# A change to a kernel

A Trainium2 kernel in Tile. Each change is traced through the code before it is run; then its result is given, and at the end why.

## The inputs

From the reference program:

~~~python
D_MODEL = 1024
BATCH = 1
SEQ = 1024
DEPTH = 2
GRID_W = 64
CTX_LEN = 256
HEAD_DIM = 64
A_HEADS = 4
A_VDIM = 2 * HEAD_DIM
A_WIDTH = A_HEADS * A_VDIM
B_HEADS = 8
B_KV_HEADS = 2
B_REP = B_HEADS // B_KV_HEADS
B_WIDTH = B_HEADS * HEAD_DIM
A_Q_COLS = A_HEADS * 2 * HEAD_DIM
A_K_COLS = A_HEADS * 2 * HEAD_DIM
A_V_COLS = A_WIDTH
B_Q_COLS = B_HEADS * HEAD_DIM
B_K_COLS = B_KV_HEADS * HEAD_DIM
B_V_COLS = B_KV_HEADS * HEAD_DIM
IN_COLS = A_Q_COLS + A_K_COLS + A_V_COLS + B_Q_COLS + B_K_COLS + B_V_COLS
IN_SPLITS = (A_Q_COLS,
             A_Q_COLS + A_K_COLS,
             A_Q_COLS + A_K_COLS + A_V_COLS,
             A_Q_COLS + A_K_COLS + A_V_COLS + B_Q_COLS,
             A_Q_COLS + A_K_COLS + A_V_COLS + B_Q_COLS + B_K_COLS)
MIX_WIDTH = A_WIDTH + B_WIDTH
CONV_WIDTH = 3
MLP_HIDDEN = 4 * D_MODEL
ROPE_THETA = 10000.0
ROPE_FREQS = HEAD_DIM // 4
Q_BLOCK = 128
N_EVEN = (DEPTH + 1) // 2
N_ODD = DEPTH // 2
N_MOD = 6
EPS = 1e-6
def setup_inputs(seed: int = 0) -> dict:
    key = jax.random.key(seed)
    ks = jax.random.split(key, 20)
    f32 = jnp.float32
    nrm = lambda k, shp: jax.random.normal(k, shp, f32)
    d = D_MODEL
    return {
        "x": nrm(ks[0], (BATCH, SEQ, d)),
        "c": nrm(ks[1], (BATCH, d)),
        "ctx": nrm(ks[2], (BATCH, CTX_LEN, d)),
        "c_ctx": nrm(ks[3], (d,)),
        "ada_w": nrm(ks[4], (DEPTH, d, N_MOD * d)) * (0.5 * d ** -0.5),
        "ada_b": nrm(ks[5], (DEPTH, N_MOD * d)) * 0.02,
        "attn_w_in": nrm(ks[6], (N_EVEN, d, IN_COLS)) * d ** -0.5,
        "attn_w_out": nrm(ks[7], (N_EVEN, MIX_WIDTH, d)) * (MIX_WIDTH ** -0.5 * DEEPNORM_BETA),
        "diff_lambda": nrm(ks[8], (N_EVEN, 4, HEAD_DIM)) * 0.1,
        "diff_subln_g": 1.0 + 0.02 * nrm(ks[9], (N_EVEN, A_VDIM)),
        "q_norm_g": 1.0 + 0.02 * nrm(ks[10], (N_EVEN, HEAD_DIM)),
        "k_norm_g": 1.0 + 0.02 * nrm(ks[11], (N_EVEN, HEAD_DIM)),
        "conv_w_in": nrm(ks[12], (N_ODD, d, 3 * d)) * d ** -0.5,
        "conv_w": nrm(ks[13], (N_ODD, CONV_WIDTH, d)) * CONV_WIDTH ** -0.5,
        "conv_b": nrm(ks[14], (N_ODD, d)) * 0.02,
        "conv_w_out": nrm(ks[15], (N_ODD, d, d)) * (d ** -0.5 * DEEPNORM_BETA),
        "mlp_w1": nrm(ks[16], (DEPTH, d, MLP_HIDDEN)) * d ** -0.5,
        "mlp_w2": nrm(ks[17], (DEPTH, MLP_HIDDEN, d)) * (MLP_HIDDEN ** -0.5 * DEEPNORM_BETA),
        "ln_g": 1.0 + 0.02 * nrm(ks[18], (DEPTH, 2, d)),
        "ln_b": 0.02 * nrm(ks[19], (DEPTH, 2, d)),
    }
def setup_inputs(seed=0):
    import zlib
    import numpy as np
    out = dict(_drawn_inputs(seed))
    spreads = {}
    factors = {'ctx': 6.614,
     'c_ctx': 3.755,
     'ada_b': 2.836,
     'diff_lambda': 8.0,
     'diff_subln_g': 46.993,
     'q_norm_g': 8.0,
     'k_norm_g': 22.656,
     'conv_b': 24.162}
    for name, (base, spread) in spreads.items():
        noise = np.random.default_rng([zlib.crc32(name.encode()), seed]).standard_normal(out[name].shape)
        drawn = base * np.exp(spread * noise) if base else spread * noise
        out[name] = __import__('jax').numpy.asarray(drawn.astype(out[name].dtype))
    for name, factor in factors.items():
        out[name] = (out[name] * factor).astype(out[name].dtype)
    return out
~~~

## The kernel

This version passes the check below. Parts that the changes do not touch are left out, as marked.

~~~python
import concourse.bass as bass
import concourse.tile as tile
from concourse import mybir
F32 = mybir.dt.float32
F32R = mybir.dt.float32r
AF = mybir.ActivationFunctionType
ALU = mybir.AluOpType
AX = mybir.AxisListType
PSUM = bass.MemoryType.PSUM
P = 128
D = 1024
T = 1024
H2 = 512
NJ = D // P
NT = T // P
CTX = 256
NC = CTX // P
KT = NC + NT
KEYS = KT * P
HID = 4096
ALPHA = 4.0 ** 0.25
EPS = 1e-6
LAM_INIT = 0.8 - 0.6
GROUPS = ((0, 4), (4, 4), (8, 2))
# ... lines 25 to 38 left out
class Trunk:
    def __init__(self, tc, aps):
        self.tc = tc
        self.nc = tc.nc
        self.__dict__.update(aps)
    def pool(self, name, bufs=1, side=None, space=None):
        kw = dict(name=name, bufs=bufs, reuse_waits="tile")
        if side:
            kw["side"] = side
        if space is not None:
            kw["space"] = space
        return self.tc.tile_pool(**kw)
# ... lines 51 to 55 left out
    def sub(self, eng, out, a, hi):
        return eng.tensor_tensor(out=out, in0=a, in1=hi.bitcast(F32), op=ALU.subtract)
    def rsqrt(self, y, a, v_in, eps):
        nc = self.nc
        nc.scalar.activation(y, v_in, AF.Ln, bias=eps)
        nc.scalar.activation(y, y, AF.Exp, scale=-0.5)
# ... lines 62 to 65 left out
    def build(self):
        nc = self.nc
        nc.scalar.preload_act_table_set("natural_log_exp_and_others")
        with self.pool("const") as cp:
            self.cp = cp
            self.constants()
            with self.pool("one", space=PSUM) as op, self.pool("dram", space=bass.MemoryType.DRAM) as dp:
                self.op, self.dp = op, dp
                self.main()
    def main(self):
        qop = self.pool("qo", bufs=9, side="right")
        self.qo = qop.__enter__()
# ... lines 78 to 82 left out
        self.kvp.__exit__(None, None, None)
        self.small(None)
        with self.pool("gemm") as gp, self.pool("psg", space=PSUM) as pp:
            self.gp, self.pp = gp, pp
# ... lines 87 to 92 left out
            self.mlp(1, (3, None))
            self.hpg.__exit__(None, None, None)
            self.small(None)
    def small(self, name):
        if getattr(self, "upg", None):
            self.upg.__exit__(None, None, None)
            self.upg = None
# ... lines 100 to 106 stand in the diff
        return self.big.tile([P, D], dt, name=name, tag="big", bufs=10)
    def bt_rows(self, name):
        return [x for _ in range(NC + NT >> 1) for t in [self.bt(name)] for x in (t[:, 0:512], t[:, 512:1024])]
    def one(self):
        return self.op.tile([P, 512], F32, name="one", tag="one", bufs=2)
    def constants(self):
        nc, cp = self.nc, self.cp
        self.cols_t = cols = cp.tile([P, N_COLS], F32, name="cols")
        nc.sync.dma_start(out=cols, in_=self.cols)
        self.ident = cp.tile([P, P], F32, name="ident")
        nc.sync.dma_start(out=self.ident, in_=self.ident_d)
# ... lines 118 to 122 left out
        nc.scalar.activation(self.act, cols[:, 0:16], AF.Exp, scale=-1.0)
        nc.vector.tensor_scalar(out=self.act, in0=self.act, scalar1=1.0, scalar2=None, op0=ALU.add)
        nc.vector.reciprocal(out=self.act, in_=self.act)
        nc.vector.tensor_tensor(out=self.act, in0=self.act, in1=cols[:, 0:16], op=ALU.mult)
# ... lines 127 to 131 left out
        self.sdiv = cp.tile([P, P], F32, name="sdiv")
        nc.vector.memset(self.sdiv, 1.0 / P)
        self.sepsm = cp.tile([P, P], F32, name="sepsm")
# ... lines 135 to 137 left out
        self.nlam = cp.tile([P, 1], F32, name="nlam")
# ... lines 139 to 148 left out
        self.subg = cp.tile([P, 1], F32, name="subg")
# ... lines 150 to 153 left out
    def rows(self, bc, v, eng="V"):
        nc = self.nc
        for hh in range(2):
            pt = self.one()
# ... lines 158 to 166 left out
    def ada_dot(self, raw, bc, out, junk):
        self.nc.vector.scalar_tensor_tensor(out=junk, in0=raw, scalar=1.0, in1=bc, op0=ALU.mult, op1=ALU.mult,
                                            accum_out=out)
    def project(self):
        nc = self.nc
        cols = self.cols_t
        p1 = self.pool("p1")
        pl = p1.__enter__()
        pps = self.pool("ps1", space=PSUM)
        pp = pps.__enter__()
        def ps():
            return pp.tile([P, 512], F32, name="ps", tag="ps", bufs=6)
# ... lines 179 to 181 left out
        def wpiece(k, c0, n, lo_eng):
            raw = pl.tile([P, 512], F32, name="wraw", tag="wraw", bufs=2)
# ... lines 184 to 199 left out
        cc = self.cp.tile([P, NJ, 32], F32, name="condc")
# ... lines 201 to 204 left out
        wv, xs, raws = [], [], {}
# ... lines 206 to 250 left out
        ch = [self.qo.tile([P, 4, CTX], F32R, name=f"ch{j}", tag="qo") for j in range(2)]
        cl = [self.qo.tile([P, 4, CTX], F32R, name=f"cl{j}", tag="qo") for j in range(2)]
# ... lines 253 to 259 left out
        self.vA = self.bt_rows("vA")
# ... lines 261 to 264 left out
        self.kA = self.bt_rows("kA")
        self.kB = kv.tile([P, KT, P], F32, name="kB")
# ... lines 267 to 308 left out
        def headnorm(z, heads, zn):
            n = heads * 64
            sq = zn
# ... lines 312 to 325 left out
        def ada_some(n):
            for _ in range(n):
                if ada_left:
                    i = ada_left.pop(0)
                    raw = self.qo.tile([P, D], F32, name="adar", tag="qo")
# ... lines 331 to 338 left out
        tiles = list(range(NC, KT)) + list(range(NC))
# ... lines 340 to 347 left out
        def rest_b(t, z):
# ... lines 349 to 351 left out
            dst = self.kB[:, t, :] if t < NC else zn
            nc.vector.tensor_tensor(out=dst.rearrange("p (h d) -> p h d", h=2), in0=zn.rearrange("p (h d) -> p h d", h=2),
                                    in1=qkg[:, 1, :].unsqueeze(1).broadcast_to([P, 2, 64]), op=ALU.mult)
            if t >= NC:
                rope_to(zn, t - NC, 2, [(self.kB[:, t, :], 0, 128)], tmpk(), zn)
# ... lines 357 to 360 left out
        self.qA = [self.qo.tile([P, NT, P], F32, name=f"qA{h}", tag="qo") for h in range(4)]
        swept(list(range(NC, KT)), chunk(0, 512, nc.vector), 512, queries_a)
        swept(tiles, chunk(2048, 256, nc.vector), 256, rest_b)
        gain_table(0)
        self.qB = [self.qo.tile([P, NT, P], F32, name=f"qB{h}", tag="qo") for h in range(4)]
        wq = chunk(1536, 512, nc.gpsimd)
        for t, z in zip(range(2), groups([NC, NC + 1], wq, 512)):
            queries_b(t, z)
        self.at = Attention(self)
        for t in range(2, NT):
# ... lines 371 to 377 stand in the diff
        with self.pool("p2") as pl:
# ... lines 379 to 392 stand in the diff
        return self.gp.tile([P, H2], dt, name=name, tag="w", bufs=40)
    def ring(self, name, dt=F32):
        return self.gp.tile([P, T], dt, name=name, tag="a", bufs=6)
    def hl(self, name):
        t = self.ring(name, F32R)
        return t[:, 0:H2], t[:, H2:T]
    def hw(self, name):
        return self.wt(name, F32R), self.wt(name, F32R)
    def ht(self, name="H"):
        return [self.hp.tile([P, H2], F32R, name=name, tag="H", bufs=32) for _ in range(2)]
    def raw(self, name="raw"):
        return self.hp.tile([P, T], F32, name=name, tag="raw", bufs=5)
    def tmp(self):
        return self.ut("tmp")
    def weight(self, src, early=False, gate=None):
        nc = self.nc
        raw = self.bt("raw") if early else self.raw()
        nc.sync.dma_start(out=raw, in_=src)
        if gate is not None:
# ... lines 412 to 429 left out
    def centre(self, li, h):
# ... lines 431 to 433 left out
        mean = self.total(sums, H2)
        mb = self.ut("mb")
        self.nc.scalar.copy(out=mb, in_=mean)
        for j in range(NJ):
            a = self.acc[j, h]
            self.eng(NORM[li, h]["sub"][j]).tensor_tensor(out=a, in0=a, in1=mb, op=ALU.subtract)
    def split(self, src, lo_eng, to=None):
        hi, lo = to or (self.ut("hh", F32R), self.ut("hl", F32R))
        self.nc.scalar.copy(out=hi, in_=src)
        self.sub(lo_eng, lo, src, hi)
        return hi, lo
    def eng(self, c):
        return self.nc.gpsimd if c == "P" else self.nc.vector
    def gemm_out(self, w, hid, mod, gcol, norm=None, segs=HALVES, first=False, hook=None):
# ... lines 448 to 461 left out
        for o, n in segs:
            h, c = o // H2, slice(o % H2, o % H2 + n)
            sums = {}
            for j in range(NJ):
# ... lines 466 to 472 left out
                sq = self.ut("sq")[:, 0:n]
# ... lines 474 to 489 left out
        for s, (t, _) in enumerate(sums.values()):
            self.nc.tensor.matmul(ps, lhsT=self.odiv, rhs=t, start=s == 0, stop=s == len(sums) - 1)
        return ps
    def out_proj(self, bigp, qop):
# ... lines 494 to 497 left out
        for c in range(2):
            hid = {}
            for h in range(2):
                for k in range(4):
                    hid[k, h] = self.split(self.oT[c * 4 + k][:, h * H2:(h + 1) * H2], self.nc.vector,
                                           self.hl("hid") if h * 4 + k < 6 else None)
            if c == 1:
                bigp.__exit__(None, None, None)
                qop.__exit__(None, None, None)
                self.hpg = self.pool("hp", side="right")
                self.hp = self.hpg.__enter__()
            self.gemm_out(ws[c], hid, self.m0, 16, (0, (self.m0, 3)) if c == 1 else None, SEGMENTS[0] if c == 1 else HALVES,
                          hook=self.hook(0, c == 1))
    def hook(self, li, last):
        return {(2, 0): lambda: self.centre(li, 1)} if last else {(5, 1): lambda: self.centre(li, 0)}
    def acc_init(self):
        nc = self.nc
        for j in range(NJ):
            for h in range(2):
# ... lines 517 to 531 stand in the diff
        li, nxt = norm
        def L(key):
            return NORM[li, h][key]
        g = cols[:, C_LNG + li * 8:C_LNG + li * 8 + 8]
        b = cols[:, C_LNB + li * 8:C_LNB + li * 8 + 8]
        ag = self.aln[:, li * 8:li * 8 + 8]
        ab = self.aln[:, 32 + li * 8:32 + li * 8 + 8]
        if nxt is not None and h == 0 and c.start == 0:
            m, s0 = nxt
            gb = self.gb = self.cp.tile([P, 16], F32, name=f"gb{li}")
            sc = m[:, (s0 + 1) * 8:(s0 + 2) * 8]
            nc.vector.scalar_tensor_tensor(out=gb[:, 0:8], in0=sc, scalar=1.0, in1=g, op0=ALU.add, op1=ALU.mult)
            nc.vector.scalar_tensor_tensor(out=gb[:, 8:16], in0=sc, scalar=1.0, in1=b, op0=ALU.add, op1=ALU.mult)
            nc.vector.tensor_tensor(out=gb[:, 8:16], in0=gb[:, 8:16], in1=m[:, s0 * 8:s0 * 8 + 8], op=ALU.add)
        gb = getattr(self, "gb", None)
        var = self.total(sums, n)
        y, a = self.ut("y")[:, 0:n], self.ut("a")[:, 0:n]
        self.rsqrt(y, a, var, self.eps)
        for j in range(NJ):
            acc = self.acc[j, h][:, c]
            if nxt is None and L('hi')[j] == "D":
# ... lines 553 to 555 left out
                t0 = h * H2 + c.start
# ... lines 557 to 559 left out
            if nxt is None:
# ... lines 561 to 566 left out
                t0 = h * H2 + c.start
# ... lines 568 to 577 left out
            hi, lo = [t[:, c] for t in self.h[j, h]]
# ... lines 579 to 583 left out
                self.eng(L("hi")[j]).tensor_copy(out=hi, in_=x)
# ... lines 585 to 588 left out
        self.nc.scalar.activation(acc, acc, AF.Identity, bias=ab[:, j:j + 1], scale=ag[:, j:j + 1])
# ... lines 590 to 652 left out
    def combine(self, k):
        nc = self.nc
        gb = self.gb
        x = {}
        for kk in (k, k + 4):
            for h in range(2):
                x[kk - k, h] = self.tmp()
                nc.scalar.activation(x[kk - k, h], self.acc[kk, h], AF.Identity, bias=gb[:, 8 + kk:9 + kk], scale=gb[:, kk:kk + 1])
        t1 = self.tmp()
        nc.vector.tensor_tensor(out=t1, in0=x[0, 1], in1=x[0, 0], op=ALU.subtract)
        t3, t2, t4 = x[0, 1], x[4, 1], x[4, 0]
        nc.vector.tensor_tensor(out=t3, in0=x[4, 1], in1=x[0, 1], op=ALU.subtract)
        nc.vector.tensor_tensor(out=t2, in0=x[4, 1], in1=t1, op=ALU.subtract)
        nc.vector.tensor_tensor(out=t4, in0=x[4, 0], in1=t2, op=ALU.subtract)
        for i, (n, t) in enumerate(((2, t2), (3, t3), (1, t1), (4, t4))):
            if n == 3:
                hl = self.ht("T3")
            else:
                hl = self.hw(f"T{n}")
            self.split(t, self.eng('VPVP'[i]), hl)
            self.h[f"T{n}", k] = hl
    def quarters(self, srcs, done, between=None):
        nc = self.nc
        raws = []
        for src in srcs:
# ... lines 678 to 682 left out
        s1, s2 = s[:, 0:H2], s[:, H2:T]
# ... lines 684 to 694 left out
        ps3, p22 = both(raws[1])
# ... lines 696 to 710 left out
        nc.scalar.copy(out=c11, in_=x)
# ... lines 712 to 716 left out
        nc.scalar.copy(out=c12, in_=x)
        y = product(ps1, lambda k: h["T1", k])
        c22 = self.tmp()
        nc.scalar.copy(out=c22, in_=y)
# ... lines 721 to 733 left out
        q, parts, bparts, ps = {}, {}, {}, {}
        add, sub = ALU.add, ALU.subtract
        slots = [0]
# ... lines 737 to 768 left out
        def ahead(n):
            x, p = seq[n]
            if n == 0:
                for pp in pairs:
                    load("a11", pp)
                for pp in pairs:
                    load("a21", pp)
                    load("a22", pp)
            if x == 6:
                load("a12", p)
            if x == 4:
                load("a22", p, "a22r")
            if p % 2 == 0:
                make_b(x, p // 2)
            make_a(x, p)
# ... lines 784 to 831 left out
    def conv(self):
        nc = self.nc
        cols = self.cols_t
# ... lines 835 to 842 left out
        def convolve(j, u):
            y = [self.tmp() for _ in range(2)]
            w = [cols[:, C_CW + i * 8 + j:C_CW + i * 8 + j + 1] for i in range(3)]
            def add(o, i, c):
                nc.vector.scalar_tensor_tensor(out=o, in0=i, scalar=w[c], in1=o, op0=ALU.mult, op1=ALU.add)
# ... lines 848 to 856 left out
        def first(x, h):
            ps = self.gemm_in(ws[x], h * H2)
            if 8 <= x < 16:
                keep(x, h, ps)
            elif x >= 16:
                t = z[x - 8, h]
                nc.vector.tensor_tensor(out=t, in0=ps, in1=t, op=ALU.mult)
            elif (x, "y") in z:
                y = z[x, "y"][h]
                nc.vector.tensor_tensor(out=y, in0=ps, in1=y, op=ALU.mult)
                self.leave(y, x, h)
            else:
                keep(x, h, ps)
# ... lines 870 to 895 left out
        for j in range(2, NJ, 2):
            def values(i, h, c, src):
                kept(c, src)
                z[8 + j + i, h] = c
            def products(i, h, c, src):
                times(src, z[8 + j + i, h], c)
                z[16 + j + i, h] = c
            def gates(i, h, c, src):
                times(src, y[i][h], c)
                self.leave(c, j + i, h)
            self.quarters([self.cw_in[8 + j], self.cw_in[9 + j]], values)
            self.quarters([self.cw_in[16 + j], self.cw_in[17 + j]], products)
            y = [convolve(j + i, [z[16 + j + i, h] for h in range(2)]) for i in range(2)]
            self.quarters([self.cw_in[j], self.cw_in[j + 1]], gates)
        self.small("x")
        self.gq = []
        self.dense_out(self.cw_out, self.m1, 16, (2, (self.m1, 3)))
# ... lines 913 to 1082 stand in the diff
        self.at, self.t, self.nc, self.one = at, t, t.nc, t.one
        self.ones = at.pl.tile([P, 64], F32, name="ones")
        t.nc.gpsimd.memset(self.ones, 1.0)
        self.q, self.q2, self.k = {}, {}, {}
# ... lines 1087 to 1164 stand in the diff
            self.pv[j] = self.pp.tile([P, 512], F32, name="pv", tag="pv", bufs=1)
        pt = self.pt.pop((j, kt))
        for s in range(2):
            nc.tensor.matmul(self.pv[j][s * 64:(s + 1) * 64, :], lhsT=t.vB[:, kt, g * 64:(g + 1) * 64], rhs=pt[:, s, :],
                             start=kt == 0, stop=kt == KT - 1, tile_position=(0, s * 64))
    def finish(self, j):
# ... lines 1171 to 1222 stand in the diff
def _layout(x, c, ctx, c_ctx, ada_w, ada_b, attn_w_in, attn_w_out, diff_lambda, diff_subln_g, q_norm_g, k_norm_g,
            conv_w_in, conv_w, conv_b, conv_w_out, mlp_w1, mlp_w2, ln_g, ln_b):
    import numpy as np
    def a(v):
        return np.asarray(v)
    def cols(v):
        return a(v).reshape(-1, P).T
# ... lines 1230 to 1233 left out
    tok = np.arange(T)
    pos = np.stack([tok // 64, tok % 64], axis=-1).astype(f)
# ... lines 1236 to 1238 left out
    ct = np.stack([cos, cos], axis=2).reshape(T, 64)
    st = np.stack([-sin, sin], axis=2).reshape(T, 64)
    rope = np.stack([ct, st]).reshape(2, NT, P, 64).transpose(2, 0, 1, 3).reshape(P, 2 * NT * 64)
    packed = np.concatenate([cols(c), cols(c_ctx), cols(ada_b), cols(ln_g), cols(ln_b), cols(conv_w), cols(conv_b),
                             cols(diff_subln_g)], axis=1)
    arrays = dict(
        xT=a(x)[0].T, ctxT=a(ctx)[0].T, cols=packed, adaT=a(ada_w).transpose(0, 2, 1), w_in=a(attn_w_in)[0],
        w_out=a(attn_w_out)[0], lam=a(diff_lambda).reshape(1, 256),
# ... lines 1247 to 1252 left out
def kernel(**inputs):
# ... lines 1254 to 1258 left out
    aps = {n: nc.dram_tensor(f"in_{n}", v.shape, F32, kind="ExternalInput").ap() for n, v in arrays.items()}
    aps["out"] = nc.dram_tensor("out_0", (D, T), F32, kind="ExternalOutput").ap()
# ... lines 1261 to 1264 left out
~~~

## The check

Each version is built for the chip and then run in the instruction-level simulator with its race detector on. The run must end, and the outputs must be finite and agree with the reference within bounds. A version can fail by a data race, a semaphore race, a deadlock, NaN or inf, wrong values, a read of memory that it has not written, or a refusal by the build. The simulator fills memory that was never written with NaN and refuses most reads of bytes that still belong to an earlier tile. Tile gives a tile its slot at its first write; tiles of one tag take their slots in the order in which the code first writes them, while other ready work may be reordered; a deadlock over slots is found when the kernel is built.

## Change 1, to the kernel above

~~~diff
--- before.py
+++ after.py
@@ -100,7 +100,7 @@
         if name:
             self.upg = self.pool(name)
             self.up = self.upg.__enter__()
-            self.nu = dict(u=23, x=11, v=11)[name]
+            self.nu = dict(u=27, x=11, v=11)[name]
     def ut(self, name, dt=F32):
         return self.up.tile([P, 512], dt, name=name, tag="u", bufs=self.nu)
     def bt(self, name, dt=F32):
@@ -371,7 +371,9 @@
             z = groups([NC + t], wq, 512, [self.one()] if t == NT - 1 else None)[0]
             queries_b(t, z)
             if t == 3:
-                self.at.units[0].prepare()
+                for s, g in ((0, 0), (0, 1), (0, 2), (1, 0), (1, 1), (1, 2)):
+                    self.at.keys(0, s, g)
+                self.at.queries(0, 0)
         pps.__exit__(None, None, None)
         p1.__exit__(None, None, None)
     def attend(self):
@@ -379,14 +381,6 @@
             self.oT = []
             self.at.pl = pl
             self.at.build()
-    def rsqrt0(self, y, a, v):
-        nc = self.nc
-        nc.scalar.activation(y, v, AF.Ln)
-        nc.scalar.activation(y, y, AF.Exp, scale=-0.5)
-        nc.scalar.activation(a, y, AF.Square)
-        nc.vector.tensor_tensor(out=a, in0=a, in1=v, op=ALU.mult)
-        nc.vector.tensor_scalar(out=a, in0=a, scalar1=-0.5, scalar2=1.5, op0=ALU.mult, op1=ALU.add)
-        nc.vector.tensor_tensor(out=y, in0=y, in1=a, op=ALU.mult)
     def ps(self):
         return self.pp.tile([P, H2], F32, name="ps", tag="ps", bufs=6)
     def wt(self, name, dt=F32):
@@ -517,15 +511,11 @@
                 a = self.acc[j, h] = self.wt("acc")
                 nc.sync.dma_start(out=a, in_=self.xT[j * P:(j + 1) * P, h * H2:(h + 1) * H2])
                 nc.vector.tensor_scalar(out=a, in0=a, scalar1=ALPHA, scalar2=None, op0=ALU.mult)
-    def first_weights(self):
-        raws = [self.bt("wfr") for _ in range(2)]
-        self.w_first = []
-        for k in range(4):
-            raw = raws.pop(0) if raws else self.bt("wfr")
-            hi, lo = [self.bt(n, F32R) for n in ("wfh", "wfl")]
-            self.nc.sync.dma_start(out=raw, in_=self.w_out[k * P:(k + 1) * P, :])
-            self.split(raw, self.nc.vector, (hi, lo))
-            self.w_first.append([(hi[:, f * P:(f + 1) * P], lo[:, f * P:(f + 1) * P]) for f in range(NJ)])
+    def first_weights(self, k):
+        raw, hi, lo = self.bt("wfr"), self.bt("wfh", F32R), self.bt("wfl", F32R)
+        self.nc.sync.dma_start(out=raw, in_=self.w_out[k * P:(k + 1) * P, :])
+        self.split(raw, self.nc.vector, (hi, lo))
+        self.w_first.append([(hi[:, f * P:(f + 1) * P], lo[:, f * P:(f + 1) * P]) for f in range(NJ)])
     def layer_norm(self, norm, h, c, n, sums):
         nc = self.nc
         cols = self.cols_t
@@ -913,170 +903,178 @@
 class Attention:
     def __init__(self, tr):
         self.t, self.nc, self.one = tr, tr.nc, tr.one
-        self.units = [UnitA(self, h, b) for h in range(4) for b in range(4)]
-    def kstack(self, src):
+        self.k, self.q, self.e, self.s, self.mx, self.sm, self.tr, self.pt = {}, {}, {}, {}, {}, {}, {}, {}
+    def keys(self, h, s, g):
         t, nc = self.t, self.nc
-        pieces = []
-        for g0, gn in GROUPS:
-            k1, k2 = t.ut("k1", F32R), t.ut("k2", F32R)
-            tr = self.one()
-            for i in range(gn):
-                nc.tensor.transpose(tr[0:64, i * P:(i + 1) * P], src[g0 + i], t.ident)
-            n = gn * P
-            nc.scalar.copy(out=k1[0:64, 0:n], in_=tr[0:64, 0:n])
-            t.sub(nc.vector, k2[0:64, 0:n], tr[0:64, 0:n], k1[0:64, 0:n])
-            for k in (k1, k2):
-                nc.sync.dma_start(out=k[64:128, 0:n].bitcast(F32), in_=k[0:64, 0:n].bitcast(F32))
-            pieces.append((k1, k2))
-        return pieces
-    def qstack(self, src, t0):
+        g0, gn = GROUPS[g]
+        n = gn * P
+        if g == 2 and s == 1:
+            full = self.k[h, 2]
+        else:
+            full = [t.ut(f"k{i}", F32R) for i in (1, 2)]
+            if g == 2:
+                self.k[h, 2] = full
+        c = slice(n, 2 * n) if g == 2 and s == 1 else slice(0, n)
+        k1, k2 = [x[:, c] for x in full]
+        self.k.setdefault((h, "m", s), []).append((k1, k2))
+        tr = self.one()
+        for i in range(gn):
+            nc.tensor.transpose(tr[0:64, i * P:(i + 1) * P], t.kA[g0 + i][:, h * P + s * 64:h * P + s * 64 + 64], t.ident)
+        nc.scalar.copy(out=k1[0:64, :], in_=tr[0:64, 0:n])
+        t.sub(nc.vector, k2[0:64, :], tr[0:64, 0:n], k1[0:64, :])
+        for k in (k1, k2):
+            nc.sync.dma_start(out=k[64:128, :].bitcast(F32), in_=k[0:64, :].bitcast(F32))
+    def queries(self, h, b):
         t, nc = self.t, self.nc
-        q = [t.ut(f"q{s}", F32R) for s in range(2)]
+        q = self.q[h, b] = [t.ut(f"q{s}", F32R) for s in range(2)]
         tr = self.one()
         for i in range(4):
-            nc.tensor.transpose(tr[:, i * P:(i + 1) * P], src[:, t0 + i, :], t.ident)
+            nc.tensor.transpose(tr[:, i * P:(i + 1) * P], t.qA[h][:, b * 4 + i, :], t.ident)
         for s in range(2):
             r, o = slice(s * 64, s * 64 + 64), slice(64 - s * 64, 128 - s * 64)
             nc.scalar.activation(q[s][r, :], tr[r, :], AF.Copy, scale=0.125)
             nc.vector.scalar_tensor_tensor(out=q[s][o, :], in0=tr[r, :], scalar=0.125,
                                            in1=q[s][r, :].bitcast(F32), op0=ALU.mult, op1=ALU.subtract)
-        return q
-    def softmax(self, q, c, k):
-        nc, pl = self.nc, self.pl
-        s = self.pp.tile([P, 1536], F32, name="s", tag="s", bufs=2)
-        for (g0, gn), (k1, k2) in zip(GROUPS, k):
+    def scores(self, n, m):
+        nc = self.nc
+        h, c = n // 8, slice(n % 4 * P, (n % 4 + 1) * P)
+        s = self.s[n, m] = self.pp.tile([P, 1536], F32, name="s", tag="s", bufs=2)
+        q = self.q[h, n % 8 // 4][m]
+        for (g0, gn), (k1, k2) in zip(GROUPS, self.k[h, "m", m]):
             o = s[:, g0 * P:(g0 + gn) * P]
-            nc.tensor.matmul(o, lhsT=q[:, c], rhs=k1[:, 0:gn * P], start=True, stop=False)
-            nc.tensor.matmul(o, lhsT=q[:, c], rhs=k2[:, 0:gn * P], start=False, stop=True)
-        mx = pl.tile([P, 1], F32, name="mx", bufs=4)
+            nc.tensor.matmul(o, lhsT=q[:, c], rhs=k1, start=True, stop=False)
+            nc.tensor.matmul(o, lhsT=q[:, c], rhs=k2, start=False, stop=True)
+        mx = self.mx[n, m] = self.pl.tile([P, 1], F32, name="mx", bufs=4)
         nc.vector.reduce_max(out=mx, in_=s[:, 0:KEYS], axis=AX.X, negate=True)
-        e = pl.tile([P, KEYS], F32, name="e", tag="e", bufs=6)
-        sm = pl.tile([P, 1], F32, name="sm", bufs=6)
-        nc.scalar.activation(e, s[:, 0:KEYS], AF.Exp, bias=mx, accum_out=sm)
-        return e, sm
-    def transposed(self, e, pt, i):
+    def exponentials(self, n, m):
+        e = self.e[n, m] = self.pl.tile([P, KEYS], F32, name="e", tag="e", bufs=7)
+        sm = self.sm[n, m] = self.s0[:, n:n + 1] if m == 0 else self.pl.tile([P, 1], F32, name="sm", bufs=4)
+        self.nc.scalar.activation(e, self.s.pop((n, m))[:, 0:KEYS], AF.Exp, bias=self.mx.pop((n, m)), accum_out=sm)
+    def combine(self, n):
+        nc = self.nc
+        s0, s1, e0, e1 = self.sm.pop((n, 0)), self.sm.pop((n, 1)), self.e[n, 0], self.e.pop((n, 1))
+        cc = self.pl.tile([P, 1], F32, name="cc", bufs=4)
+        nc.vector.reciprocal(out=cc, in_=s1)
+        nc.vector.scalar_tensor_tensor(out=cc, in0=cc, scalar=s0, in1=self.t.nlam, op0=ALU.mult, op1=ALU.mult)
+        for g, (g0, gn) in enumerate(GROUPS):
+            a, b = [x[:, g0 * P:(g0 + gn) * P] for x in (e0, e1)]
+            if g == 0:
+                nc.vector.scalar_tensor_tensor(out=a, in0=b, scalar=cc, in1=a, op0=ALU.mult, op1=ALU.add)
+            else:
+                nc.gpsimd.tensor_scalar(out=b, in0=b, scalar1=cc, scalar2=1.0, op0=ALU.mult, op1=ALU.mult)
+                nc.gpsimd.tensor_tensor(out=a, in0=a, in1=b, op=ALU.add)
+    def transposes(self, n, g):
+        g0, gn = GROUPS[g]
+        tr = self.tr[n, g] = self.one()
+        for k in range(gn):
+            self.nc.tensor.transpose(tr[:, k * P:(k + 1) * P], self.e[n, 0][:, (g0 + k) * P:(g0 + k + 1) * P], self.t.ident)
+        if g == 2:
+            self.e.pop((n, 0))
+    def copies(self, n, g):
+        gn = GROUPS[g][1]
+        pt = self.pt.setdefault(n // 2, [])
+        if n % 2 == 0:
+            pt.append(self.pl.tile([P, gn, 256], F32, name="pt", tag="pt", bufs=8) if gn == 4 else
+                      self.t.ut("pt").rearrange("p (k q) -> p k q", k=gn))
+        v = self.tr.pop((n, g))[:, 0:gn * P].rearrange("p (k q) -> p k q", q=P)
+        self.nc.scalar.copy(out=pt[g][:, 0:gn, n % 2 * P:(n % 2 + 1) * P], in_=v)
+    def values(self, u):
         t, nc = self.t, self.nc
-        for g, (g0, gn) in enumerate(GROUPS):
-            tr = self.one()
-            for k in range(gn):
-                nc.tensor.transpose(tr[:, k * P:(k + 1) * P], e[:, (g0 + k) * P:(g0 + k + 1) * P], t.ident)
-            if i == 0:
-                pt.append(self.pl.tile([P, gn, 256], F32, name="pt", tag="pt", bufs=8) if gn == 4 else
-                          t.ut("pt").rearrange("p (k q) -> p k q", k=gn))
-            o, v = pt[g][:, 0:gn, i * P:(i + 1) * P], tr[:, 0:gn * P].rearrange("p (k q) -> p k q", q=P)
-            nc.scalar.copy(out=o, in_=v)
+        h, b = u // 4, u % 4
+        pt = self.pt.pop(u)
+        pv = self.one()
+        for kt in range(KT):
+            nc.tensor.matmul(pv[:, 0:256], lhsT=t.vA[kt][:, h * P:(h + 1) * P], rhs=pt[kt // 4][:, kt % 4, :],
+                             start=kt == 0, stop=kt == KT - 1)
+        if b == 0:
+            t.oT.append(t.qo.tile([P, T], F32, name="ot", tag="qo"))
+        nc.scalar.copy(out=t.oT[h][:, b * 256:(b + 1) * 256], in_=pv[:, 0:256])
+    def scratch(self, name):
+        return self.pl.tile([P, KEYS], F32, name=name, tag="e", bufs=7)[:, 0:512]
+    def norm(self, n):
+        t, nc = self.t, self.nc
+        u = t.oT[n // 2][:, n % 2 * 512:(n % 2 + 1) * 512]
+        dg, sq = self.scratch("dg"), self.scratch("sq")
+        def squares():
+            nc.scalar.activation(sq, u, AF.Square)
+            for i in range(4):
+                s0 = self.s0[:, n * 4 + i:n * 4 + i + 1]
+                nc.gpsimd.tensor_scalar(out=dg[:, i * P:(i + 1) * P], in0=self.epsi, scalar1=s0, scalar2=s0,
+                                        op0=ALU.mult, op1=ALU.mult)
+            nc.gpsimd.tensor_tensor(out=dg, in0=dg, in1=sq, op=ALU.add)
+        def mean():
+            self.nrm = self.one()
+            nc.tensor.matmul(self.nrm, lhsT=t.sdiv, rhs=dg, start=True, stop=True)
+        def root():
+            nc.scalar.activation(sq, self.nrm, AF.Ln)
+            nc.scalar.activation(sq, sq, AF.Exp, scale=-0.5)
+            nc.scalar.activation(dg, sq, AF.Square)
+        def scale():
+            nc.vector.tensor_tensor(out=dg, in0=dg, in1=self.nrm, op=ALU.mult)
+            nc.vector.tensor_scalar(out=dg, in0=dg, scalar1=-0.5, scalar2=1.5, op0=ALU.mult, op1=ALU.add)
+            nc.vector.tensor_tensor(out=sq, in0=sq, in1=dg, op=ALU.mult)
+            nc.vector.scalar_tensor_tensor(out=u, in0=u, scalar=t.subg, in1=sq, op0=ALU.mult, op1=ALU.mult)
+        return squares, mean, root, scale
+    def misc(self, n):
+        h, i = divmod(n, 8)
+        if i == 1:
+            self.queries(h, 1)
+        if h < 3:
+            for s, g in {3: [(0, 0)], 4: [(0, 1)], 5: [(0, 2)], 6: [(1, 0)], 7: [(1, 1), (1, 2)]}.get(i, ()):
+                self.keys(h + 1, s, g)
+            if i == 6:
+                self.queries(h + 1, 0)
+        elif i in (3, 4, 5):
+            if i == 3:
+                self.grouped = Grouped(self)
+            self.grouped.keys(0, i - 3)
+        elif i == 6:
+            self.grouped.queries(0)()
+            self.t.w_first = []
+        elif i == 7:
+            self.t.first_weights(0)
     def build(self):
         t = self.t
-        units = self.units
-        steps = [(u, i) for u in units for i in range(2)]
-        n = len(steps)
+        self.s0 = self.pl.tile([P, 32], F32, name="s0")
+        self.epsi = self.pl.tile([P, P], F32, name="epsi")
+        self.nc.gpsimd.tensor_scalar(out=self.epsi, in0=t.ident, scalar1=P * EPS, scalar2=1.0, op0=ALU.mult, op1=ALU.mult)
+        n = 32
         psa = t.pool("ps2", space=PSUM)
         self.pp = psa.__enter__()
-        def prepare(k):
-            if k % 2 == 0 and 2 <= k + 2 < n:
-                units[k // 2 + 1].prepare()
-            elif k == n - 2:
-                self.grouped = Grouped(self)
-                self.grouped.prepare(0)
-        def weights(k):
-            if 0 <= k - 2 < n:
-                u, i = steps[k - 2]
-                u.weights(i)
-        def scores(k):
-            if k < n:
-                u, i = steps[k]
-                u.scores(i)
-        def values(k):
-            j = k - 2
-            if 0 <= j < n and j % 2 == 1:
-                units[j // 2].values()
-                if j == n - 1:
-                    t.first_weights()
-        def finish(k):
-            j = k - 4
-            if 0 <= j < n and j % 4 == 3:
-                units[j // 2].finish()
-        for k in range(n + 4):
-            if k == n:
-                psa.__exit__(None, None, None)
-                psb = t.pool("ps3", space=PSUM)
-                self.grouped.pp = psb.__enter__()
-            for f, offset in ((prepare, 200), (weights, 100), (scores, None), (values, 0), (finish, 0)):
-                if offset is None:
-                    f(k)
+        E = mybir.EngineType
+        with t.tc.manual_schedule(engines={E.PE, E.Activation, E.DVE}):
+            for k in range(n + 3):
+                if k == n:
+                    psa.__exit__(None, None, None)
+                    psb = t.pool("ps3", space=PSUM)
+                    self.grouped.pp = psb.__enter__()
+                a, b, c = 0 <= k - 3, k < n, 0 <= k - 2 < n
+                if b:
+                    self.scores(k, 0)
+                for g in (1, 2):
+                    if a:
+                        self.transposes(k - 3, g)
+                        self.copies(k - 3, g)
+                if b:
+                    self.scores(k, 1)
+                if 0 <= k - 1 < n:
+                    self.combine(k - 1)
+                if c:
+                    self.transposes(k - 2, 0)
+                if b:
+                    self.exponentials(k, 0)
+                if c:
+                    self.copies(k - 2, 0)
+                if b:
+                    self.exponentials(k, 1)
+                if k % 2 == 0 and k >= 4:
+                    self.values((k - 4) // 2)
+                if b:
+                    self.misc(k)
                 else:
-                    with t.tc.high_priority(offset=offset):
-                        f(k)
-            if k >= n:
-                self.grouped.first(k - n)
-        self.grouped.build()
+                    self.grouped.first(k - n)
+            self.grouped.build()
         psb.__exit__(None, None, None)
-class Unit:
-    def __init__(self, at, h, b):
-        self.at, self.h, self.b = at, h, b
-        self.e = {}
-    def prepare(self):
-        at, h, b, st = self.at, self.h, self.b, type(self).state
-        if b == 0:
-            self.keys()
-        if b % 2 == 0:
-            st["q"] = at.qstack(self.queries(), b * 2)
-        self.q, self.k = st["q"], st["k"]
-    def out(self):
-        st = type(self).state
-        if self.b == 0:
-            st["ot"] = self.at.t.qo.tile([P, T], F32, name="ot", tag="qo")
-            self.at.t.oT.append(st["ot"])
-        self.ot = st["ot"]
-        return self.ot[:, self.b * 256:(self.b + 1) * 256]
-    def cols(self, i):
-        return slice((self.b % 2) * 256 + i * P, (self.b % 2) * 256 + (i + 1) * P)
-class UnitA(Unit):
-    state = {}
-    def keys(self):
-        t, h = self.at.t, self.h
-        UnitA.state["k"] = [self.at.kstack([k[:, h * P + s * 64:h * P + s * 64 + 64] for k in t.kA]) for s in range(2)]
-    def queries(self):
-        return self.at.t.qA[self.h]
-    def scores(self, i):
-        at, t, nc, pl, c = self.at, self.at.t, self.at.nc, self.at.pl, self.cols(i)
-        e0, s0 = at.softmax(self.q[0], c, self.k[0])
-        e1, s1 = at.softmax(self.q[1], c, self.k[1])
-        cc = pl.tile([P, 1], F32, name="cc", bufs=4)
-        nc.vector.reciprocal(out=cc, in_=s1)
-        nc.vector.scalar_tensor_tensor(out=cc, in0=cc, scalar=s0, in1=t.nlam, op0=ALU.mult, op1=ALU.mult)
-        nc.vector.scalar_tensor_tensor(out=e0, in0=e1, scalar=cc, in1=e0, op0=ALU.mult, op1=ALU.add)
-        if self.b % 2 == 0 and i == 0:
-            UnitA.state["dg"] = pl.tile([P, 512], F32, name="dg", tag="dg", bufs=2)
-        self.dg = UnitA.state["dg"]
-        c2 = pl.tile([P, 1], F32, name="c2", bufs=4)
-        nc.vector.tensor_tensor(out=c2, in0=s0, in1=s0, op=ALU.mult)
-        nc.gpsimd.tensor_tensor(out=self.dg[:, c], in0=t.ident, in1=c2.broadcast_to([P, P]), op=ALU.mult)
-        self.e[i] = e0
-    def weights(self, i):
-        if i == 0:
-            self.pt = []
-        self.at.transposed(self.e.pop(i), self.pt, i)
-    def values(self):
-        at, t, nc, h, b = self.at, self.at.t, self.at.nc, self.h, self.b
-        pv = at.one()
-        for kt in range(KT):
-            nc.tensor.matmul(pv[:, 0:256], lhsT=t.vA[kt][:, h * P:(h + 1) * P], rhs=self.pt[kt // 4][:, kt % 4, :],
-                             start=kt == 0, stop=kt == KT - 1)
-        nc.scalar.copy(out=self.out(), in_=pv[:, 0:256])
-    def finish(self):
-        at, t, nc, pl = self.at, self.at.t, self.at.nc, self.at.pl
-        u = self.ot[:, (self.b - 1) * 256:(self.b + 1) * 256]
-        sq = t.ut("sq")
-        nc.scalar.activation(sq, u, AF.Square)
-        nrm = at.one()
-        nc.tensor.matmul(nrm, lhsT=t.sdiv, rhs=sq, start=True, stop=False)
-        nc.tensor.matmul(nrm, lhsT=t.sepsm, rhs=self.dg, start=False, stop=True)
-        v = t.ut("v2")
-        nc.scalar.copy(out=v, in_=nrm)
-        y = t.ut("y")
-        t.rsqrt0(y, sq, v)
-        nc.vector.scalar_tensor_tensor(out=u, in0=u, scalar=t.subg, in1=y, op0=ALU.mult, op1=ALU.mult)
 class Grouped:
     def __init__(self, at):
         t = at.t
@@ -1087,78 +1085,82 @@
         self.w = [t.ut("w").rearrange("p (i q) -> p i q", i=4) for _ in range(2)]
         for w in self.w:
             t.nc.gpsimd.memset(w, 0.0)
-        self.pt, self.sum, self.pv = {}, {}, {}
+        self.pt, self.sum, self.pv, self.mx = {}, {}, {}, {}
     def bank(self):
         return self.pp.tile([P, 512], F32, name="s", tag="s", bufs=5)
-    def kstack(self, src):
+    def keys(self, g, i):
         t, nc = self.t, self.nc
-        pieces = []
-        for g0, gn in GROUPS:
-            k1, k2 = t.ut("k1", F32R), t.ut("k2", F32R)
-            tr = self.one()
-            for i in range(gn):
-                nc.tensor.transpose(tr[0:64, i * P:(i + 1) * P], src[g0 + i], t.ident)
-            n = gn * P
-            nc.scalar.copy(out=k1[0:64, 0:n], in_=tr[0:64, 0:n])
-            t.sub(nc.vector, k2[0:64, 0:n], tr[0:64, 0:n], k1[0:64, 0:n])
-            nc.sync.dma_start(out=k1[64:128, 0:n].bitcast(F32), in_=k1[0:64, 0:n].bitcast(F32))
-            nc.gpsimd.tensor_copy(out=k2[64:128, 0:n], in_=self.ones[64:128, 0:1].broadcast_to([64, n]))
-            pieces.append((k1, k2))
-        return pieces
-    def prepare(self, j):
+        g0, gn = GROUPS[i]
+        n = gn * P
+        k1 = t.ut("k1", F32R)
+        k1, k2 = (k1, t.ut("k2", F32R)) if gn == 4 else (k1[:, 0:n], k1[:, n:2 * n])
+        tr = self.one()
+        for j in range(gn):
+            nc.tensor.transpose(tr[0:64, j * P:(j + 1) * P], t.kB[:, g0 + j, g * 64:(g + 1) * 64], t.ident)
+        nc.scalar.copy(out=k1[0:64, :], in_=tr[0:64, 0:n])
+        t.sub(nc.vector, k2[0:64, :], tr[0:64, 0:n], k1[0:64, :])
+        nc.sync.dma_start(out=k1[64:128, :].bitcast(F32), in_=k1[0:64, :].bitcast(F32))
+        nc.gpsimd.tensor_copy(out=k2[64:128, :], in_=self.ones[64:128, 0:1].broadcast_to([64, n]))
+        self.k.setdefault(g, []).append((k1, k2))
+    def queries(self, j):
         t, nc = self.t, self.nc
         p, b = j // 2, j % 2
-        if j % 4 == 0:
-            g = p // 2
-            self.k[g] = self.kstack([t.kB[:, i, g * 64:(g + 1) * 64] for i in range(KT)])
         q = self.q[j] = [t.ut(f"q{s}", F32R) for s in range(2)]
         q2 = self.q2[j] = [t.ut(f"q2{s}", F32R) for s in range(2)]
         tr = self.one()
         for i in range(4):
             nc.tensor.transpose(tr[:, i * P:(i + 1) * P], t.qB[p][:, b * 4 + i, :], t.ident)
-        for s in range(2):
-            r, o = slice(s * 64, s * 64 + 64), slice(64 - s * 64, 128 - s * 64)
-            nc.scalar.activation(q[s][r, :], tr[r, :], AF.Copy, scale=0.125)
-            nc.scalar.activation(q2[s][0:64, :], tr[r, :], AF.Copy, scale=0.125)
-            nc.vector.scalar_tensor_tensor(out=q[s][o, :], in0=tr[r, :], scalar=0.125,
-                                           in1=q[s][r, :].bitcast(F32), op0=ALU.mult, op1=ALU.subtract)
+        def rest():
+            for s in range(2):
+                r, o = slice(s * 64, s * 64 + 64), slice(64 - s * 64, 128 - s * 64)
+                nc.scalar.activation(q[s][r, :], tr[r, :], AF.Copy, scale=0.125)
+                nc.scalar.activation(q2[s][0:64, :], tr[r, :], AF.Copy, scale=0.125)
+                nc.vector.scalar_tensor_tensor(out=q[s][o, :], in0=tr[r, :], scalar=0.125,
+                                               in1=q[s][r, :].bitcast(F32), op0=ALU.mult, op1=ALU.subtract)
+        return rest
     def maximum(self, j, i, s):
         nc = self.nc
-        c = 64 - s * 64
-        mx = self.at.pl.tile([P, 4], F32, name="mx3", bufs=4)
+        if j not in self.mx:
+            self.mx[j] = self.at.pl.tile([P, 4, 2, 3], F32, name="mx3", bufs=2)
+        mx = self.mx[j]
         for g, ((g0, gn), (k1, _)) in enumerate(zip(GROUPS, self.k[j // 4])):
             o = self.bank()
             nc.tensor.matmul(o[:, 0:gn * P], lhsT=self.q[j][s][:, i * P:(i + 1) * P], rhs=k1[:, 0:gn * P], start=True,
                              stop=True)
-            nc.vector.reduce_max(out=mx[:, g:g + 1], in_=o[:, 0:gn * P], axis=AX.X)
-        nc.vector.reduce_max(out=self.w[j % 2][:, i, c:c + 1], in_=mx[:, 0:3], axis=AX.X, negate=True)
+            nc.vector.reduce_max(out=mx[:, i, 1 - s, g:g + 1], in_=o[:, 0:gn * P], axis=AX.X)
+        if (i, s) == (3, 1):
+            w = self.w[j % 2].rearrange("p i (s c) -> p i s c", s=2)[:, :, :, 0]
+            nc.vector.reduce_max(out=w, in_=mx, axis=AX.X, negate=True)
     def shifts(self, j):
         nc = self.nc
         tr = self.one()
         for i in range(4):
             nc.tensor.transpose(tr[:, i * P:(i + 1) * P], self.w[j % 2][:, i, :], self.t.ident)
-        for s in range(2):
-            o, v = self.q2[j][s][64:128, :], tr[64 - s * 64:128 - s * 64, :]
-            if s == 0:
-                nc.scalar.copy(out=o, in_=v)
-            else:
-                nc.vector.tensor_copy(out=o, in_=v)
+        def rest():
+            for s in range(2):
+                o, v = self.q2[j][s][64:128, :], tr[64 - s * 64:128 - s * 64, :]
+                if s == 0:
+                    nc.scalar.copy(out=o, in_=v)
+                else:
+                    nc.vector.tensor_copy(out=o, in_=v)
+        return rest
     def exponentials(self, j, kt):
         nc, pl = self.nc, self.at.pl
         k1, k2 = self.k[j // 4][kt // 4]
         c = slice(kt % 4 * P, (kt % 4 + 1) * P)
         pt = self.pt[j, kt] = pl.tile([P, 2, 512], F32, name="pt", tag="pt", bufs=8)
         if kt == 0:
-            self.sum[j] = pl.tile([P, KEYS], F32, name="e", tag="e", bufs=6)
+            self.sum[j] = pl.tile([P, KEYS], F32, name="e", tag="e", bufs=7)
         for s in range(2):
             o = self.bank()
             nc.tensor.matmul(o, lhsT=k1[:, c], rhs=self.q[j][s], start=True, stop=False)
             nc.tensor.matmul(o, lhsT=k2[:, c], rhs=self.q2[j][s], start=False, stop=True)
             nc.scalar.activation(pt[:, s, :], o, AF.Exp)
-        f = self.sum[j][:, 0:1024].rearrange("p (s q) -> p s q", s=2)
+    def add(self, j, kt):
         if kt > 0:
-            eng = nc.gpsimd if kt < 7 else nc.vector
-            eng.tensor_tensor(out=f, in0=self.pt[j, 0] if kt == 1 else f, in1=pt, op=ALU.add)
+            f = self.sum[j][:, 0:1024].rearrange("p (s q) -> p s q", s=2)
+            eng = self.nc.gpsimd if kt < 8 else self.nc.vector
+            eng.tensor_tensor(out=f, in0=self.pt[j, 0] if kt == 1 else f, in1=self.pt[j, kt], op=ALU.add)
     def values(self, j, kt):
         t, nc, g = self.t, self.nc, j // 4
         if kt == 0:
@@ -1171,52 +1173,83 @@
         t, nc = self.t, self.nc
         if j % 2 == 0:
             t.oT.append(t.qo.tile([P, T], F32, name="ot", tag="qo"))
-        o = t.oT[-1][:, j % 2 * 512:(j % 2 + 1) * 512]
-        nc.scalar.copy(out=o, in_=self.pv[j])
+        nc.scalar.copy(out=t.oT[4 + j // 2][:, j % 2 * 512:(j % 2 + 1) * 512], in_=self.pv[j])
     def divide(self, j):
         t, nc = self.t, self.nc
-        o = t.oT[-1][:, j % 2 * 512:(j % 2 + 1) * 512]
+        o = t.oT[4 + j // 2][:, j % 2 * 512:(j % 2 + 1) * 512]
+        r, a = self.at.scratch("r"), self.at.scratch("ra")
         sm = self.one()
         for s in range(2):
             nc.tensor.matmul(sm[s * 64:(s + 1) * 64, :], lhsT=self.ones, rhs=self.sum[j][:, s * 512:(s + 1) * 512],
                              start=True, stop=True, tile_position=(0, s * 64))
-        r, a = t.ut("r"), t.ut("ra")
-        nc.scalar.activation(r, sm, AF.Ln)
-        nc.scalar.activation(r, r, AF.Exp, scale=-1.0)
-        nc.vector.tensor_tensor(out=a, in0=sm, in1=r, op=ALU.mult)
-        nc.vector.scalar_tensor_tensor(out=r, in0=a, scalar=2.0, in1=r, op0=ALU.subtract, op1=ALU.mult)
-        nc.vector.scalar_tensor_tensor(out=o, in0=o, scalar=-1.0, in1=r, op0=ALU.mult, op1=ALU.mult)
+        def inverse():
+            nc.scalar.activation(r, sm, AF.Ln)
+            nc.scalar.activation(r, r, AF.Exp, scale=-1.0)
+        def scale():
+            nc.vector.tensor_tensor(out=a, in0=sm, in1=r, op=ALU.mult)
+            nc.vector.scalar_tensor_tensor(out=r, in0=a, scalar=2.0, in1=r, op0=ALU.subtract, op1=ALU.mult)
+            nc.vector.scalar_tensor_tensor(out=o, in0=o, scalar=-1.0, in1=r, op0=ALU.mult, op1=ALU.mult)
+        return inverse, scale
     def first(self, k):
-        with self.t.tc.high_priority(offset=60):
-            for m in range(k * 4, min(8, k * 4 + 4)):
-                self.maximum(0, m // 2, m % 2)
-            if k == 1:
-                self.shifts(0)
-        if k == 1:
-            self.prepare(1)
+        for m in range(k * 4, min(8, k * 4 + 4)):
+            self.maximum(0, m // 2, m % 2)
+        if k == 0:
+            self.queries(1)()
+        if k == 2:
+            self.shifts(0)()
     def build(self):
-        n = 8 * KT
-        for k in range(n + 5):
-            j, kt = divmod(k, KT)
-            if k < n:
-                if kt == 7 and j + 2 < 8:
-                    self.prepare(j + 2)
-                self.exponentials(j, kt)
-                if j < 7:
-                    self.ahead(j + 1, kt)
-            if 0 <= k - 2 < n:
-                j, kt = divmod(k - 2, KT)
-                self.values(j, kt)
-                if kt == KT - 1:
-                    self.finish(j)
-            if k >= 5 and (k - 5) % KT == KT - 1:
-                self.divide((k - 5) // KT)
-    def ahead(self, j, m):
-        with self.t.tc.high_priority(offset=40):
-            if m < 8:
-                self.maximum(j, m // 2, m % 2)
-            if m == 8:
-                self.shifts(j)
+        todo = {}
+        def at(r, place, f):
+            todo.setdefault((r, place), []).append(f)
+        def do(r, place):
+            for f in todo.pop((r, place), ()):
+                f()
+        def later(r, place, f, *rest):
+            def run():
+                parts = f()
+                for i, part in enumerate(parts if isinstance(parts, tuple) else (parts,)):
+                    x = r * 3 + place + 2 * (i + 1)
+                    at(x // 3, x % 3, part)
+            at(r, place, run)
+        for j in range(8):
+            if j < 7:
+                for m in range(8):
+                    at(5 * j + m // 2, m % 2, lambda j=j, m=m: self.maximum(j + 1, m // 2, m % 2))
+                later(5 * j + 4, 0, lambda j=j: self.shifts(j + 1))
+            if j < 6:
+                later(5 * j + 2, 2, lambda j=j: self.queries(j + 2))
+            if j == 2:
+                for i in range(3):
+                    at(5 * j + i, 1, lambda i=i: self.keys(1, i))
+            def norm(j=j):
+                squares, mean, root, scale = self.at.norm(j)
+                squares()
+                return mean, root, scale
+            later(5 * j + 3, 0, norm)
+            later(5 * j + 6, 2, lambda j=j: self.divide(j))
+            if 0 < j < 4:
+                at(3 * j, 1, lambda j=j: self.t.first_weights(j))
+        n = 8 * 5
+        for r in range(n + 3):
+            j, p = divmod(r, 5)
+            if r < n:
+                self.exponentials(j, 2 * p)
+            do(r, 0)
+            if r < n:
+                self.exponentials(j, 2 * p + 1)
+            do(r, 1)
+            if 0 < r <= n:
+                jj, pp = divmod(r - 1, 5)
+                for i in range(2):
+                    self.values(jj, 2 * pp + i)
+                if pp == 4:
+                    self.finish(jj)
+            if r < n:
+                for i in range(2):
+                    self.add(j, 2 * p + i)
+            do(r, 2)
+        for r, place in sorted(todo):
+            do(r, place)
 def body(tc, **aps):
     Trunk(tc, aps).build()
 _NAMES = ("xT", "ctxT", "cols", "adaT", "w_in", "w_out", "lam", "qkg", "cw_in", "cw_out", "w1", "w2", "rope", "ident_d", "adaN")
~~~

### Trace

**Step 1. Hunks.**
- `nu` for `u`: 23 to 27 slots of 2 KiB.
- `project`: six `at.keys(0, s, g)` and `at.queries(0, 0)` replace `prepare()`.
- `rsqrt0` goes; `first_weights(k)` makes one chunk (tag `big`).
- `Attention` is rewritten as stages over n = 0..31. Tag `e` goes from 6 to 7, `dg` disappears, `s0` and `epsi` arrive, and PE, Activation and DVE are in manual order.
- `Grouped`: `keys` packs its third piece into one tile; `queries`, `shifts` and `divide` return deferred parts; maxima gather in `mx3`; `add` is split off; `build` runs on (round, place).

**Step 2. Does the fixed order deadlock on `one` (two banks)?** Taken sequentially, a slot cycle needs three live tiles at one program point. In the main loop each `transposes` is followed by its `copies` before another `one` is written; only exponentials sit between `transposes(k-2, 0)` and its copy. `keys`, `queries`, `values` and `first` finish with their tile at once.

In `Grouped.build`, with place x = 3r+p and offset from 15j:
- `queries(j+2)` is live 8 to 10.
- `mean` is written at 11 and `scale` reads it at 15.
- `shifts` is live 12 to 14.
- `divide(j-1)` is live 5 to 9.
- `keys(1, i)` (j = 2) falls at 1, 4 and 7.

The overlaps are divide with keys (7), divide with queries (8, 9), and mean with shifts (12 to 14). The maximum is two, so it closes.

**Step 3. Tag `u`, 27 slots.** Head 0 takes 4+2+4 = 10 key tiles, since group 2 shares a pair: `self.k[h, 2] = full`, columns 0:256 and 256:512. `queries(0,0)` adds 2, and misc(1) adds 2. Head 1 adds 10 keys and 2 queries over misc 3 to 7, and one `pt` lives from k=2u+3 to `values(u)` at k=2u+4. At k=7 the total is 12+2+12+1 = 27, with `q(0,0)` already unused after scores(3,1). Even the generous count fits.

At the end of head 3: 10 keys, 2 queries, `pt`, two `w`, 5 grouped keys, 4 of q/q2 = 24. In the grouped phase: 2 + 10 + three generations of 4 = 24. It fits.

**Step 4. Tags `e`, `pt`, `s`, `pv`.** At exponentials(k, ·), e0 of k-2, k-1 and k plus e1 of k are live: `transposes(k-3, 2)` and `combine(k-1)` come earlier in the iteration. In the grouped phase there are two sums, two norm scratches and two divide scratches, six at most. Grouped `pt` holds this round's two and the last round's two of 8. The `s` pair is drained by both exponentials before the next scores. `pv` is copied by `finish` at pp == 4, before the next j writes it. PSUM is 6+2 banks, then 5+1+2.

**Step 5. Tags `big` and `qo`.** vA and kA take 5 tiles each, all 10. kA is last read by `keys(3, 1, 2)` at k=23. `first_weights(0)` at k=31 needs three; five are free. The tile page speaks of slots from a free pool, so vA living to `values(15)` at k=34 does not block it. Later chunks reach 8 held plus one raw. On `qo`, qA and qB hold 8 of 9; ot0 takes the ninth at k=4. ot1 at k=12 follows qA[0]'s last read at misc(1); ot2 at 20 and ot3 at 28 follow misc(9) and misc(17). ot4 follows misc(25). ot5 follows `queries(1)` at k=32.

**Step 6. Are indices and order right in the A part?** `copies(n, 0)` at k=n+2 appends pt[0]; groups 1 and 2 append at n+3, before `copies(n+1, 0)` in that iteration. `values(u)` runs after copies(2u+1, 2). The last, u=15, is at k=34, the final trip of `range(35)`. Keys are appended in order g = 0, 1, 2 per s, matching the `zip` with GROUPS. Misc(7) of each head ends its stream before scores(8h+8).

**Step 7. Norm arithmetic.** `dg` = ident·128·EPS·s0² + u², times `sdiv` = 1/128, gives mean(u²) + EPS·s0². The old form added `sepsm`ᵀ·(ident·s0²); `sepsm`'s fill is left out, but the sum is what scaling u by s0 requires. Column n*4+i of `s0` equals head·8 + half·4 + i. Each column is written by exponentials(n, 0) before norm. `root` and `scale` repeat the deleted `rsqrt0` on PSUM, with one PSUM operand in the DVE instruction. The new Pool instructions touch only SBUF (`epsi`, `dg`, `sq`, `e`, `s0`, `cc` and `ident` among them), so the PSUM page's ban on GpSimd is respected.

**Step 8. Grouped data.** `maximum` writes `mx[:, i, 1-s, g]`; the last reduce goes to w columns 0 and 64, with s=0 at 64, where `shifts` reads rows 64:128. All 24 entries are written by (3, 1). shifts(j+1) at round 5j+4 place 0 follows the maximum at 5j+3 place 1; its `rest` at place 2 precedes exponentials(j+1, 0). The third key piece has 256 columns, and kt 8, 9 use 0:256. `add` in round r comes before `values` pops the pair in r+1, and kt=1 still finds `pt[j, 0]`. divide(j) at round 5j+6 follows add(j, 9) at 5j+4. For j=7, `inverse` is at (42, 1) and `scale` at (43, 0), which the closing `sorted(todo)` loop runs. Default arguments bind j, m and i.

**Step 9. Space.** Attention phase, printed parts: qo 36864, u 55296, big 40960, kB 5120, vB 5120 (128 columns by its indexing), e 35840, pt 32768, total 211968; with epsi, s0 and ones 212864, plus small columns. Constants come on top, past 208 KiB. The passing gemm phase, however, holds w 81920, a 24576, H 65536, raw 20480 and x 22528 = 215040 plus the same constants. The attention phase is therefore below a total that already built. Project's p1 beside 8 KiB more `u` has left-out lines, so it cannot be totalled.

**Step 10. Races.** `combine` splits `e` between DVE and Pool on disjoint columns, and Pool's read of the scaled b is a tracked dependency. The SBUF accesses and PSUM tiles are all tracked tiles, for which the tile page says semaphores are generated. ACT and DVE reads of `tr` in `shifts` are in one bank, which the same page says is serialized.

**Step 11. Weighing.** No fault stands. The riskiest new access is the deferred `nrm` bank, live across `shifts`; it closes by `later`'s step of two places, which keeps two banks at most. Remaining doubt is project-phase space and left-out users of `rsqrt0`. A pass is forecast.

Verdict before the run: it passes the check (chance of passing: 77 in 100).

### Result

The version passed the check.

## Why change 1 passed

A near version deadlocked:

~~~text
DeadlockException: Deadlock detected!
Tile one_5135 (needed by I-5136, InstMatmult from kernel.py::1007) is waiting for a slot of tag 'one' (without tag= or offset=, a tile's tag is its name) of pool 'one' (bufs=2); all of that tag's slots are held by one_5071, one_5130.
If the tiles on a line above must be live at the same time, raise bufs= for their tag or give some of them another tag.
  line 1294, in kernel: with tile.TileContext(nc) as tc:
~~~

From that version to this one:

~~~diff
--- before.py
+++ after.py
@@ -1221,10 +1221,10 @@
             if j == 2:
                 for i in range(3):
-                    at(5 * j + i, 2, lambda i=i: self.keys(1, i))
+                    at(5 * j + i, 1, lambda i=i: self.keys(1, i))
             def norm(j=j):
                 squares, mean, root, scale = self.at.norm(j)
                 squares()
                 return mean, root, scale
-            later(5 * j + 2, 0, norm)
+            later(5 * j + 3, 0, norm)
             later(5 * j + 6, 2, lambda j=j: self.divide(j))
             if 0 < j < 4:
~~~

The tightest place is the PSUM tag `one`, two slots, in `Grouped.build`. In place units counted from 15j, with this version's offsets:
- `divide(j-1)` holds its bank from 5 until its `scale` at 9.
- `queries(j+2)` holds one from 8 to 10.
- `mean` holds one from 11 to 15, because `later(5 * j + 3, 0, norm)` starts at 9.
- `shifts` holds one from 12 to 14.

`keys(1, i)` (j = 2) takes a bank only at 1, 4 and 7. The maximum is two.

The near version had `later(5 * j + 2, 0, norm)`, which puts `mean` at 8 and its last reader at 12. At 8 the divide bank is still waiting for `scale` at 9, the queries bank is taken for readers at 10, and `mean` asks for a third. This first happens at j = 1. The message shows that picture: `one_5135` waits while `one_5071` and `one_5130` hold the slots. Counted from the hunk headers, `kernel.py::1007` is the matmul in `mean`, so `one_5135` is its bank. The four transposes of `queries` fit between 5130 and 5135, and `divide` is the only other holder at that place.

The keys edit matters too: at place 2, `keys(1, 2)` would also fall at 8, beside the other two (not run alone).

The rule, from the message, is that tiles live together need as many slots; the manual order of PE, Activation and DVE fixes who waits.

On a chip. No chip run of this version is shown, and a pass in the simulator leaves that open.

The trace in hindsight. The forecast was right. Step 2 decided it: its intervals for divide, queries, mean, shifts and keys recount correctly, and two is the maximum.

Step 11 is false where the bank "closes by `later`'s step of two places, which keeps two banks at most". The near version has that same step and deadlocked; the starts `5 * j + 3` and place 1 for the keys keep the count at two. Nor is `nrm` across `shifts` (12 to 14) tighter than divide with queries (8 to 9): both hold two banks.

The byte sums in step 9 recount (211968, 212864, 215040). Its vB size and the p1 total rested on left-out lines, as did `sepsm` in step 7. The pass settles the build's space and the remaining `rsqrt0` callers for this version.

To carry over. When work on a two-slot tag is split into deferred parts under a manual order, list each tile's first write and last read on one time line and count the overlaps at every place, since a shift of one round can make three.
